# A change to a kernel

A Trainium2 kernel in Tile. Each change is traced through the code before it is run; then its result is given, and at the end why.

## The inputs

From the reference program:

~~~python
D_MODEL = 1024
BATCH = 1
SEQ = 512
DEPTH = 2
GRID_W = 64
CTX_LEN = 256
HEAD_DIM = 64
N_Q_HEADS = 8
N_KV_HEADS = 2
ATTN_WIDTH = N_Q_HEADS * HEAD_DIM
KV_WIDTH = 2 * N_KV_HEADS * HEAD_DIM
CONV_CH = D_MODEL - ATTN_WIDTH
CONF_K = 31
ROPE_AXIS_DIM = HEAD_DIM // 2
ROPE_THETA = 10000.0
Q_BLOCK = 128
EVEN_IN = ATTN_WIDTH + KV_WIDTH + 2 * CONV_CH
SC_K = 3
N_EXPERTS = 16
EC_CAPACITY = 2
EXPERT_FF = 1024
N_MOD = 6
EPS = 1e-6
N_EVEN = (DEPTH + 1) // 2
N_ODD = DEPTH // 2
kernel_name = "hybrid_attn_conformer_shortconv_ec_moe_dit"
_drawn_inputs = setup_inputs
def setup_inputs(seed: int = 0) -> dict:
    key = jax.random.key(seed)
    ks = iter(jax.random.split(key, 32))
    def nrm(shape, s):
        return jax.random.normal(next(ks), shape, jnp.float32) * s
    def gain(shape):
        return 1.0 + nrm(shape, 0.1)
    L, D, E, F = DEPTH, D_MODEL, N_EXPERTS, EXPERT_FF
    return {
        "x": nrm((BATCH, SEQ, D), 1.0),
        "c": nrm((BATCH, D), 1.0),
        "ctx": nrm((BATCH, CTX_LEN, D), 1.0),
        "c_ctx": nrm((D,), 1.0),
        "ada_w": nrm((L, D, N_MOD * D), 0.5 * D ** -0.5),
        "ada_b": nrm((L, N_MOD * D), 0.1),
        "norm1_g": gain((L, D)),
        "norm2_g": gain((L, D)),
        "ev_w_in": nrm((N_EVEN, D, EVEN_IN), D ** -0.5),
        "ev_q_g": gain((N_EVEN, HEAD_DIM)),
        "ev_k_g": gain((N_EVEN, HEAD_DIM)),
        "ev_conv_w": nrm((N_EVEN, CONF_K, CONV_CH), CONF_K ** -0.5),
        "ev_conv_b": nrm((N_EVEN, CONV_CH), 0.02),
        "ev_ln_g": gain((N_EVEN, CONV_CH)),
        "ev_ln_b": nrm((N_EVEN, CONV_CH), 0.02),
        "ev_w_out": nrm((N_EVEN, ATTN_WIDTH + CONV_CH, D), (ATTN_WIDTH + CONV_CH) ** -0.5),
        "sc_w_in": nrm((N_ODD, D, 3 * D), D ** -0.5),
        "sc_conv_w": nrm((N_ODD, SC_K, D), SC_K ** -0.5),
        "sc_w_out": nrm((N_ODD, D, D), D ** -0.5),
        "moe_w_r": nrm((L, D, E), D ** -0.5),
        "moe_w_gate": nrm((L, E, D, F), D ** -0.5),
        "moe_w_up": nrm((L, E, D, F), D ** -0.5),
        "moe_w_down": nrm((L, E, F, D), F ** -0.5),
        "final_g": gain((D,)),
    }
def setup_inputs(seed=0):
    import zlib
    import numpy as np
    out = dict(_drawn_inputs(seed))
    spreads = {}
    factors = {'ctx': 5.438,
     'ev_q_g': 8.0,
     'ev_k_g': 8.0,
     'ev_conv_b': 8.0,
     'ev_ln_g': 2.944,
     'ev_ln_b': 8.0}
    for name, (base, spread) in spreads.items():
        noise = np.random.default_rng([zlib.crc32(name.encode()), seed]).standard_normal(out[name].shape)
        drawn = base * np.exp(spread * noise) if base else spread * noise
        out[name] = jnp.asarray(drawn.astype(out[name].dtype))
    for name, factor in factors.items():
        out[name] = (out[name] * factor).astype(out[name].dtype)
    return out
~~~

## The kernel

This version passes the check below.

~~~python
from contextlib import ExitStack
import concourse.bass as bass
import concourse.tile as tile
from concourse import mybir
from concourse.masks import make_identity
from concourse._compat import with_exitstack
F32 = mybir.dt.float32
F32R = mybir.dt.float32r
I32 = mybir.dt.int32
U32 = mybir.dt.uint32
AF = mybir.ActivationFunctionType
OP = mybir.AluOpType
AX = mybir.AxisListType
D = 1024
S = 512
KD = D // 128
NT = S // 128
NCTX = 2
NE = 16
EPS = 1e-6
TAPS = 31
PADW = 544
@with_exitstack
def backbone(ctx, tc, x, c, cx, c_ctx, ada_w, ada_b, norm1_g, norm2_g, ev_w_in, ev_q_g, ev_k_g,
             ev_conv_w, ev_conv_b, ev_ln_g, ev_ln_b, ev_w_out, sc_w_in, sc_conv_w, sc_w_out,
             moe_w_r, moe_w_gate, moe_w_up, moe_w_down, final_g, rope_cos, rope_sin, out):
    nc = tc.nc
    pe, act, dve, pool = nc.tensor, nc.scalar, nc.vector, nc.gpsimd
    ctx.enter_context(tc.manual_schedule())
    keep = ctx.enter_context(tc.tile_pool(name="keep", bufs=1))
    ringp = ctx.enter_context(tc.tile_pool(name="ringp", bufs=4))
    bigp = ctx.enter_context(tc.tile_pool(name="bigp", bufs=9))
    wp = ctx.enter_context(tc.tile_pool(name="wp", bufs=3))
    tp = ctx.enter_context(tc.tile_pool(name="tp", bufs=11))
    pp = ctx.enter_context(tc.tile_pool(name="pp", bufs=5))
    sp = ctx.enter_context(tc.tile_pool(name="sp", bufs=4))
    psum = ctx.enter_context(tc.tile_pool(name="psum", bufs=1, space=bass.MemoryType.PSUM))
    cnt = [0]
    def nm(p):
        cnt[0] += 1
        return f"{p}{cnt[0]}"
    def T(shape, dt=F32):
        return tp.tile(shape, dt, tag="t", name=nm("t"))
    def BIG(shape, dt=F32):
        return bigp.tile(shape, dt, tag="big", name=nm("big"))
    def W(shape, dt=F32):
        return wp.tile(shape, dt, tag="w", name=nm("w"))
    def P3(shape, dt=F32):
        return pp.tile(shape, dt, tag="p", name=nm("p"))
    def C4(shape, dt=F32):
        return tp.tile(shape, dt, tag="t", name=nm("t"))
    def RING(shape):
        return ringp.tile(shape, F32, tag="ring", name=nm("ring"))
    slots = [0]
    def SLOT(shape):
        slots[0] += 1
        i = (slots[0] - 1) % 14
        return RING(shape) if i < 4 else W(shape) if i < 7 else BIG(shape)
    def PA(shape):
        return psum.tile(shape, F32, tag="pa", name=nm("pa"), bufs=2)
    def PB(shape):
        return psum.tile(shape, F32, tag="pb", name=nm("pb"), bufs=4)
    def SM(shape, dt=F32, tag="sm", bufs=24):
        return sp.tile(shape, dt, tag=tag, name=nm("sm"), bufs=bufs)
    def K(shape, name, dt=F32):
        return keep.tile(shape, dt, tag=name, name=name)
    def bcast_rows(src, n):
        return bass.AP(tensor=src.tensor, offset=src.offset, ap=[[0, 128], [1, n]])
    hall = K([128, NT, D], "hall")
    h = [hall[:, t] for t in range(NT)]
    for t in range(NT):
        nc.sync.dma_start(h[t], x[0, t * 128:(t + 1) * 128, :])
    va = T([128, 128])
    act.dma_start(va[0:96], ada_b.rearrange("l (j p) -> (l j) p", p=128))
    act.dma_start(va[96:112], norm1_g.rearrange("l (j p) -> (l j) p", p=128))
    act.dma_start(va[112:128], norm2_g.rearrange("l (j p) -> (l j) p", p=128))
    vb = T([128, 128])
    act.dma_start(vb[36:44], c.rearrange("l (j p) -> (l j) p", p=128))
    act.dma_start(vb[44:52], c_ctx.rearrange("(j p) -> j p", p=128))
    act.dma_start(vb[0:4], ev_conv_b.rearrange("l (j p) -> (l j) p", p=128))
    act.dma_start(vb[4:8], ev_ln_g.rearrange("l (j p) -> (l j) p", p=128))
    act.dma_start(vb[8:12], ev_ln_b.rearrange("l (j p) -> (l j) p", p=128))
    act.dma_start(vb[12:36], sc_conv_w.rearrange("l k (j p) -> (l k j) p", p=128))
    vc = T([128, 128])
    act.dma_start(vc[0:124], ev_conv_w.rearrange("l k (j p) -> (l k j) p", p=128))
    qkg = K([128, 128], "qkg")
    pool.dma_start(qkg[:, 0:64], bcast_rows(ev_q_g, 64))
    pool.dma_start(qkg[:, 64:128], bcast_rows(ev_k_g, 64))
    cst = K([128, 2, NT, 32], "cst")
    pool.dma_start(cst[:, 0], rope_cos.rearrange("(t p) f -> p t f", p=128))
    pool.dma_start(cst[:, 1], rope_sin.rearrange("(t p) f -> p t f", p=128))
    wr = K([128, 2, KD, NE], "wr")
    for l in range(2):
        pool.dma_start(wr[:, l], moe_w_r[l].rearrange("(k p) e -> p k e", p=128))
    wra = K([128, KD, 32], "wra")
    pool.memset(wra, 0.0)
    ident = K([128, 128], "ident")
    make_identity(nc, ident)
    ones = K([128, 128], "ones")
    dve.memset(ones, 1.0)
    G5 = K([128, D], "G5")
    iota = K([128, S], "iota")
    pool.iota(iota, pattern=[[1, S]], base=0, channel_multiplier=0, allow_small_or_imprecise_dtypes=True)
    def vec_T(src, n, name):
        p = PB([128, 128])
        pe.transpose(p[:, 0:n], src[0:n, :], ident[0:n, 0:n])
        dst = K([128, n], name)
        dve.tensor_copy(dst, p[:, 0:n])
        return dst
    vbT = vec_T(vb, 52, "vbT")
    vaT = vec_T(va, 128, "vaT")
    vcT = vec_T(vc, 124, "vcT")
    csil = K([128, KD, 32], "csil")
    dve.memset(csil, 0.0)
    act.activation(csil[:, :, 0], vbT[:, 36:44], AF.Silu)
    act.activation(csil[:, :, 1], vbT[:, 44:52], AF.Silu)
    mT = [[K([128, 48], f"mT{l}{b}") for b in range(2)] for l in range(2)]
    def ada_finish(l, r, ps):
        st = T([128, 4, 128])
        act.copy(st, ps.rearrange("p (a b) -> p a b", b=128))
        pt = PB([128, 4, 4, 32])
        for cb in range(4):
            pe.transpose(pt[:, cb], st[:, cb, :], ident)
        for b in range(2 if l == 0 and r == 0 else 1):
            dve.tensor_tensor(
                mT[l][b][:, r * 16:(r + 1) * 16].rearrange("p (g a) -> p a g", a=4),
                pt[:, :, :, b],
                vaT[:, l * 48 + r * 16:l * 48 + (r + 1) * 16].rearrange("p (g a) -> p a g", a=4),
                op=OP.add)
    def ada_chunk(l, r, k):
        w = RING([128, 2048])
        nc.sync.dma_start(w, ada_w[l, k * 128:(k + 1) * 128, r * 2048:(r + 1) * 2048])
        return w
    def ada_vec_steps(l, rounds):
        for r in rounds:
            acc = [C4([128, 512]) for _ in range(4)]
            for k in range(KD):
                w = ada_chunk(l, r, k)
                for g in range(4):
                    wg = w[:, g * 512:(g + 1) * 512]
                    if k == 0:
                        dve.tensor_scalar(acc[g], wg, csil[:, k, 0:1], None, op0=OP.mult)
                    else:
                        dve.scalar_tensor_tensor(acc[g], wg, csil[:, k, 0:1], acc[g], op0=OP.mult, op1=OP.add)
                yield
            yield
            ps = PB([128, 512])
            for g in range(4):
                pe.matmul(ps[32 * g:32 * g + 32, :], ones[:, 0:32], acc[g], start=True, stop=True,
                          tile_position=(0, 32 * g))
            ada_finish(l, r, ps)
    def ada_steps(jobs, ahead):
        ws = {}
        ps = None
        for i, (l, r, k) in enumerate(jobs):
            for n in range(i, min(i + ahead + 1, len(jobs))):
                if n not in ws:
                    ws[n] = ada_chunk(*jobs[n])
            w = ws.pop(i)
            if k == 0:
                ps = PB([128, 512])
            for g in range(4):
                pe.matmul(ps[32 * g:32 * g + 32, :], csil[:, k, :], w[:, g * 512:(g + 1) * 512],
                          start=(k == 0), stop=(k == KD - 1), tile_position=(0, 32 * g))
            if k == KD - 1:
                ada_finish(l, r, ps)
            yield
    def mod_scale(l, b, g0, s0, name):
        a = K([128, KD], name)
        dve.scalar_tensor_tensor(a, mT[l][b][:, s0 * 8:s0 * 8 + 8], 1.0, vaT[:, g0:g0 + 8],
                                 op0=OP.add, op1=OP.mult)
        return a
    def row_bcast(col, dst):
        for half in range(2):
            p = PB([128, 4, 128])
            for j in range(4):
                dg = T([128, 128])
                dve.tensor_scalar(dg, ident, col[:, half * 4 + j:half * 4 + j + 1], None, op0=OP.mult)
                pe.matmul(p[:, j], ones, dg, start=True, stop=True)
            act.copy(dst[half], p.rearrange("p a b -> p (a b)"))
    def gate_rows(l):
        G2 = [C4([128, 512]) for _ in range(2)]
        row_bcast(mT[l][0][:, 16:24], G2)
        return G2
    def router_setup(l):
        a2 = mod_scale(l, 0, 112 + l * 8, 4, f"a2_{l}")
        sh2 = mT[l][0][:, 24:32]
        for k in range(KD):
            pool.tensor_scalar(wra[:, k, 0:NE], wr[:, l, k], a2[:, k:k + 1], None, op0=OP.mult)
        pc = PB([128, NE])
        for k in range(KD):
            pe.matmul(pc, sh2[:, k:k + 1].to_broadcast([128, 128]), wr[:, l, k], start=(k == 0), stop=(k == KD - 1))
        cb = SM([128, NE])
        dve.tensor_copy(cb, pc)
        return a2, sh2, cb
    def newton(v, ss, inv, n):
        dve.tensor_scalar(v, ss, inv, EPS, op0=OP.mult, op1=OP.add)
        ii = SM([128, n], I32, tag=f"nt{n}", bufs=4)
        dve.tensor_scalar(ii, v.bitcast(I32), 1, None, op0=OP.logical_shift_right)
        y = SM([128, n], tag=f"nt{n}", bufs=4)
        dve.tensor_scalar(y.bitcast(I32), ii, -1.0, float(0x5F3759DF), op0=OP.mult, op1=OP.add)
        dve.tensor_scalar(v, v, -0.5, None, op0=OP.mult)
        t = SM([128, n], tag=f"nt{n}", bufs=4)
        for _ in range(3):
            dve.tensor_tensor(t, y, y, op=OP.mult)
            dve.tensor_tensor(t, t, v, op=OP.mult)
            dve.scalar_tensor_tensor(y, t, 1.5, y, op0=OP.add, op1=OP.mult)
        return y
    def rms_rstd(tiles):
        n = len(tiles)
        ss = SM([128, n])
        for i, a in enumerate(tiles):
            junk = PA([128, D])
            act.activation(junk, a, AF.Square, accum_out=ss[:, i:i + 1])
        v = SM([128, n], tag=f"nt{n}", bufs=4)
        return newton(v, ss, 1.0 / D, n)
    def normalise(tiles, dst):
        rstd = rms_rstd(tiles)
        for i, a in enumerate(tiles):
            dve.tensor_scalar(dst[i], a, rstd[:, i:i + 1], None, op0=OP.mult)
    def split(hi, lo, src):
        act.copy(hi, src)
        pool.tensor_tensor(lo, src, hi.bitcast(F32), op=OP.subtract)
    def norm_T(xr, n, a, sh, hi, lo, hook=None, ks=range(KD), lag=2):
        w = n * 128
        for k in ks:
            p = PB([128, w])
            for t in range(n):
                pe.transpose(p[:, t * 128:(t + 1) * 128], xr[t][:, k * 128:(k + 1) * 128], ident)
            f = T([128, w])
            act.activation(f, p, AF.Identity, scale=a[:, k:k + 1], bias=sh[:, k:k + 1])
            dve.tensor_copy(hi(k), f)
            (pool if k % 2 else dve).tensor_tensor(lo(k), f, hi(k).bitcast(F32), op=OP.subtract)
            if hook and k >= lag:
                hook(k - lag)
        if hook:
            for k in range(KD - lag, KD):
                hook(k)
    def mm3(o, terms, first=True, last=True):
        n = len(terms)
        for i, (ah, al, bh, bl) in enumerate(terms):
            pe.matmul(o, ah, bh, start=first and i == 0, stop=False)
            pe.matmul(o, ah, bl, start=False, stop=False)
            pe.matmul(o, al, bh, start=False, stop=last and i == n - 1)
    def load_piece(src, c0, slot=None):
        w = (slot or RING)([128, KD, 256])
        nc.sync.dma_start(w, src[:, c0:c0 + 256].rearrange("(k p) n -> p k n", p=128))
        return w
    def split_cols(w, j):
        hl = W([128, 2, KD, 128], F32R)
        split(hl[:, 0], hl[:, 1], w[:, :, j * 128:(j + 1) * 128])
        return hl[:, 0], hl[:, 1]
    def split_rows(w, kh):
        hl = W([128, 2, 4, 256], F32R)
        split(hl[:, 0], hl[:, 1], w[:, kh * 4:(kh + 1) * 4, :])
        return hl[:, 0], hl[:, 1]
    def run_units(units, ahead=2, done=None):
        done = done or {}
        for i in range(min(ahead, len(units))):
            if i not in done:
                done[i] = units[i][0]()
        for i, (_, run) in enumerate(units):
            if i + ahead < len(units):
                done[i + ahead] = units[i + ahead][0]()
            run(done.pop(i))
    def chan_mm(p, w, Hh, Hl, mid=None):
        for kh in range(2):
            mm3(p, [(w[0][:, k], w[1][:, k], Hh[k], Hl[k]) for k in range(kh * 4, kh * 4 + 4)],
                first=(kh == 0), last=(kh == 1))
            if kh == 0 and mid:
                mid()
    def tok_mm(p, w, kh, Zh, Zl, n, mid=None):
        for t in range(n):
            ts_ = slice(t * 128, (t + 1) * 128)
            mm3(p[:, t], [(Zh[kh * 4 + k][:, ts_], Zl[kh * 4 + k][:, ts_], w[0][:, k], w[1][:, k])
                          for k in range(4)], first=(kh == 0 and t % 2 == 0), last=(kh == 1 and t % 2 == 1))
    xr = [BIG([128, 2, D]) for _ in range(2)]
    xr1 = [xr[t // 2][:, t % 2] for t in range(NT)]
    normalise(h, xr1)
    for _ in ada_steps([(0, 0, k) for k in range(KD)], 0):
        pass
    adas = ada_steps([(0, r, k) for r in (1, 2) for k in range(KD)] + [(1, 0, k) for k in range(KD)], 2)
    def fill(n):
        for _ in range(n):
            next(adas, None)
    a1 = mod_scale(0, 0, 96, 1, "a1_0")
    ac = mod_scale(0, 1, 96, 1, "ac_0")
    win = ev_w_in[0]
    pu0 = load_piece(win, 768, BIG)
    pg0 = load_piece(win, 1280, BIG)
    hc = BIG([128, 2, D])
    nc.sync.dma_start(hc, cx[0].rearrange("(t p) d -> p t d", p=128))
    hch = [hc[:, t] for t in range(NCTX)]
    hnh = [BIG([128, 4, S], F32R) for _ in range(2)]
    hnl = [BIG([128, 4, S], F32R) for _ in range(2)]
    Hh = [hnh[k // 4][:, k % 4] for k in range(KD)]
    Hl = [hnl[k // 4][:, k % 4] for k in range(KD)]
    raws = {"u0": pu0, "g0": pg0}
    first = {}
    def first_mm(p, w):
        def f(k):
            mm3(p, [(w[0][:, k], w[1][:, k], Hh[k], Hl[k])], first=(k == 0), last=(k == KD - 1))
        return f
    first[0] = split_cols(raws["u0"], 0)
    first_p = PB([128, S])
    norm_T(xr1, NT, a1, mT[0][0][:, 0:8], lambda k: Hh[k], lambda k: Hl[k], first_mm(first_p, first[0]))
    gpads = [None] * 4
    accs = [None] * 4
    def conv_steps():
        for j in range(4):
            while gpads[j] is None:
                yield
            pair = [C4([128, S]), C4([128, S])]
            gp = gpads[j]
            accs[j] = pair[0]
            dve.tensor_scalar(pair[0], gp[:, 0:S], vcT[:, j:j + 1], vbT[:, j:j + 1], op0=OP.mult, op1=OP.add)
            dve.tensor_scalar(pair[1], gp[:, 1:1 + S], vcT[:, 4 + j:5 + j], None, op0=OP.mult)
            yield
            for k in range(2, TAPS):
                acc = pair[k % 2]
                dve.scalar_tensor_tensor(acc, gp[:, k:k + S], vcT[:, k * 4 + j:k * 4 + j + 1], acc,
                                         op0=OP.mult, op1=OP.add)
                yield
            dve.tensor_tensor(pair[0], pair[0], pair[1], op=OP.add)
            yield
    conv = conv_steps()
    def taps(n):
        for _ in range(n):
            next(conv, None)
    qt = BIG([128, NT, 512])
    kvt = BIG([128, NT + NCTX, 256])
    ck = {}
    def need(name, c0):
        def f():
            raws[name] = load_piece(win, c0)
        return f
    def glu_units(j):
        def run_u(w):
            if j == 0:
                ck["u"] = first_p
                return
            ck["u"] = PB([128, S])
            chan_mm(ck["u"], w, Hh, Hl)
        def run_g(w):
            psg = PB([128, S])
            chan_mm(psg, w, Hh, Hl)
            sg = T([128, S])
            act.activation(sg, psg, AF.Sigmoid)
            gp = gpads[j] = C4([128, PADW])
            pool.memset(gp[:, 0:15], 0.0)
            pool.memset(gp[:, 15 + S:PADW], 0.0)
            dve.tensor_tensor(gp[:, 15:15 + S], ck["u"], sg, op=OP.mult)
        return [(lambda: split_cols(raws[f"u{j // 2}"], j % 2), run_u),
                (lambda: split_cols(raws[f"g{j // 2}"], j % 2), run_g)]
    def ctx_prep():
        xc = BIG([128, 2, D])
        xc1 = [xc[:, t] for t in range(NCTX)]
        normalise(hch, xc1)
        ck["h"] = BIG([128, KD, 256], F32R)
        ck["l"] = BIG([128, KD, 256], F32R)
        def flip_ctx(k):
            norm_T(xc1, NCTX, ac, mT[0][1][:, 0:8], lambda k: ck["h"][:, k], lambda k: ck["l"][:, k], ks=[k])
        return [lambda k=k: flip_ctx(k) for k in range(KD)]
    def kv_unit(kh):
        def run(w):
            if kh == 0:
                ck["p"] = PA([128, NT, 256])
                ck["c"] = PA([128, NCTX, 256])
            tok_mm(ck["p"], w, kh, Hh, Hl, NT)
            tok_mm(ck["c"], w, kh, [ck["h"][:, k] for k in range(KD)], [ck["l"][:, k] for k in range(KD)], NCTX)
            if kh == 1:
                act.copy(kvt[:, 0:NT], ck["p"])
                act.copy(kvt[:, NT:NT + NCTX], ck["c"])
        return (lambda: split_rows(raws["kv"], kh), run)
    def q_unit(i, kh):
        def run(w):
            if kh == 0:
                ck["p"] = PA([128, NT, 256])
            tok_mm(ck["p"], w, kh, Hh, Hl, NT)
            if kh == 1:
                act.copy(qt[:, :, i * 256:(i + 1) * 256], ck["p"])
        return (lambda: split_rows(raws[f"q{i}"], kh), run)
    rs = {}
    def head_rstd(tag, srcs, nhead):
        n = len(srcs) * nhead
        ss = SM([128, n], tag=f"ss{tag}", bufs=1)
        for t, a in enumerate(srcs):
            sq = T([128, nhead, 64])
            act.activation(sq, a.rearrange("p (a b) -> p a b", b=64), AF.Square)
            dve.tensor_reduce(ss[:, t * nhead:(t + 1) * nhead], sq, axis=AX.X, op=OP.add)
        vv = SM([128, n], tag=f"nt{tag}", bufs=1)
        rs[tag] = SM([128, n], tag=f"rs{tag}", bufs=1)
        dve.tensor_copy(rs[tag], newton(vv, ss, 1.0 / 64, n))
    def k_stats():
        head_rstd("k", [kvt[:, t, 0:128] for t in range(NT + NCTX)], 2)
    def q_stats(half):
        head_rstd(f"q{half}", [qt[:, t, half * 256:(half + 1) * 256] for t in range(NT)], 4)
    tabs = []
    def rope_tables():
        for i in range(2):
            tb = G5[:, i * 512:(i + 1) * 512].rearrange("p (a b c) -> p a b c", a=4, b=NT)
            g1 = qkg[:, i * 64:i * 64 + 32]
            g2 = qkg[:, i * 64 + 32:i * 64 + 64]
            for n_, (cs, g) in enumerate(((0, g1), (1, g2), (0, g2), (1, g1))):
                pool.tensor_tensor(tb[:, n_], cst[:, cs], g[:, None, :].to_broadcast([128, NT, 32]), op=OP.mult)
            tabs.append(tb)
    def rope(x1, x2, tb, u, d1, d2):
        pool.tensor_tensor(u[0], x1, tb[0], op=OP.mult)
        pool.tensor_tensor(u[1], x2, tb[1], op=OP.mult)
        pool.tensor_tensor(u[2], x2, tb[2], op=OP.mult)
        pool.tensor_tensor(u[3], x1, tb[3], op=OP.mult)
        pool.tensor_tensor(d1, u[0], u[1], op=OP.subtract)
        pool.tensor_tensor(d2, u[2], u[3], op=OP.add)
    KA = BIG([128, 2, (NT + NCTX) * 128], F32R)
    KB = BIG([128, 2, (NT + NCTX) * 128], F32R)
    dve.tensor_copy(KB[64:96], ones[64:96, 0:1][:, :, None].to_broadcast([32, 2, (NT + NCTX) * 128]))
    QT = [BIG([128, 4, S], F32R) for _ in range(2)]
    NK = NT + NCTX
    def k_prep():
        kn = P3([128, NK, 2, 64])
        dve.tensor_tensor(kn, kvt[:, :, 0:128].rearrange("p t (a b) -> p t a b", b=64),
                          rs["k"].rearrange("p (t a) -> p t a", a=2)[:, :, :, None].to_broadcast([128, NK, 2, 64]),
                          op=OP.mult)
        kr = P3([128, NK, 2, 64])
        dve.tensor_tensor(kr[:, NT:].rearrange("p t a b -> p (t a) b"), kn[:, NT:].rearrange("p t a b -> p (t a) b"),
                          qkg[:, 64:128][:, None, :].to_broadcast([128, 2 * NCTX, 64]), op=OP.mult)
        for a in range(2):
            u = T([128, 4, NT, 32])
            rope(kn[:, 0:NT, a, 0:32], kn[:, 0:NT, a, 32:64], [tabs[1][:, i] for i in range(4)],
                 [u[:, i] for i in range(4)], kr[:, 0:NT, a, 0:32], kr[:, 0:NT, a, 32:64])
        def halves_k(t):
            k2 = T([128, 2, 2, 2, 64], F32R)
            src = kr[:, t][:, :, None, :].to_broadcast([128, 2, 2, 64])
            dve.tensor_copy(k2[:, :, 0], src)
            dve.tensor_tensor(k2[:, :, 1], src, k2[:, :, 0].bitcast(F32), op=OP.subtract)
            return lambda: flip_k(t, k2)
        def flip_k(t, k2):
            p = PB([128, 2, 2, 128])
            for kv in range(2):
                for i in range(2):
                    pe.transpose(p[:, kv, i], k2[:, kv, i].bitcast(F32).rearrange("p a b -> p (a b)"), ident)
            act.copy(KA[:, :, t * 128:(t + 1) * 128], p[:, :, 0])
            act.copy(KB[0:64, :, t * 128:(t + 1) * 128], p[0:64, :, 1])
        return [lambda t=t: halves_k(t) for t in range(NK)]
    def q_prep(t, half):
        hs = slice(half * 4, half * 4 + 4)
        qq = P3([128, 2, 4, 64])
        qn, qr = qq[:, 0], qq[:, 1]
        dve.tensor_tensor(qn, qt[:, t].rearrange("p (a b) -> p a b", b=64)[:, hs],
                          rs[f"q{half}"][:, t * 4:t * 4 + 4][:, :, None].to_broadcast([128, 4, 64]), op=OP.mult)
        u = T([128, 4, 4, 32])
        rope(qn[:, :, 0:32], qn[:, :, 32:64], [tabs[0][:, i, t][:, None, :].to_broadcast([128, 4, 32]) for i in range(4)],
             [u[:, i] for i in range(4)], qr[:, :, 0:32], qr[:, :, 32:64])
        def halves_q():
            q2 = T([128, 4, 2, 64], F32R)
            dve.tensor_copy(q2[:, :, 0], qr)
            dve.tensor_tensor(q2[:, :, 1], qr, q2[:, :, 0].bitcast(F32), op=OP.subtract)
            return lambda: flip_q(q2)
        def flip_q(q2):
            p = PB([128, 4, 128])
            for i in range(4):
                pe.transpose(p[:, i], q2[:, i].bitcast(F32).rearrange("p a b -> p (a b)"), ident)
            act.copy(QT[half][:, :, t * 128:(t + 1) * 128], p)
        return halves_q
    units = (glu_units(0) + glu_units(1) + [kv_unit(0), kv_unit(1), q_unit(0, 0), q_unit(0, 1)] + glu_units(2)
             + [q_unit(1, 0), q_unit(1, 1)] + glu_units(3))
    later = []
    def advance(limit=None):
        todo = later[:limit]
        del later[:len(todo)]
        new = []
        for f in todo:
            g = f()
            if g:
                new += g if isinstance(g, list) else [g]
        later.extend(new)
    hooks = {0: [need("kv", 512), ctx_prep], 1: [need("q0", 0), rope_tables], 3: [need("u1", 1024)],
             4: [need("g1", 1536)], 5: [k_stats, k_prep], 6: [need("q1", 256)],
             7: [lambda: q_stats(0), lambda: q_prep(0, 0), lambda: q_prep(1, 0)],
             8: [lambda: q_prep(2, 0), lambda: q_prep(3, 0)],
             10: [lambda: score(0, 0, 0)],
             11: [lambda: score(0, 0, 1), lambda: score(0, 0, 2), lambda: q_stats(1)],
             12: [lambda: score(0, 0, 3), lambda: score(0, 1, 0), lambda: score(0, 1, 1),
                  lambda: q_prep(0, 1), lambda: q_prep(1, 1)],
             13: [lambda: score(0, 1, 2), lambda: score(0, 1, 3), lambda: max_rows(0)]}
    TU = [9] * 9 + [6, 5, 3, 2, 2]
    def wrap(i, u):
        def run(w):
            fill(1)
            u[1](w)
            advance(4)
            for f in hooks.get(i, []):
                g = f()
                if g:
                    later.extend(g if isinstance(g, list) else [g])
            taps(TU[i])
        return (u[0], run)
    def ln_steps():
        pm = PB([128, S])
        for j in range(4):
            pe.matmul(pm, ones, accs[j], start=(j == 0), stop=(j == 3))
        yield
        pv = None
        for j in range(4):
            dve.scalar_tensor_tensor(accs[j], pm, -1.0 / S, accs[j], op0=OP.mult, op1=OP.add)
            if j % 2:
                yield
        pv = PB([128, NT])
        for j in range(4):
            sq = T([128, S])
            act.activation(sq, accs[j], AF.Square)
            for t in range(NT):
                pe.matmul(pv[:, t:t + 1], sq[:, t * 128:(t + 1) * 128], ones[:, 0:1], start=(j == 0 and t == 0),
                          stop=(j == 3 and t == 3))
            yield
        rstd = newton(SM([128, NT], tag="nt4", bufs=4), pv, 1.0 / S, NT)
        yield
        yy = PB([128, S])
        for t in range(NT):
            dg = T([128, 128])
            dve.tensor_scalar(dg, ident, rstd[:, t:t + 1], None, op0=OP.mult)
            pe.matmul(yy[:, t * 128:(t + 1) * 128], ones, dg, start=True, stop=True)
        yield
        for j in range(4):
            dve.tensor_tensor(accs[j], accs[j], yy, op=OP.mult)
            yield
        yield "tail"
        for j in range(4):
            act.activation(accs[j], accs[j], AF.Silu, scale=vbT[:, 4 + j:5 + j], bias=vbT[:, 8 + j:9 + j])
            act.copy(gh[:, j], accs[j])
            dve.tensor_tensor(gl[:, j], accs[j], gh[:, j].bitcast(F32), op=OP.subtract)
    ln = ln_steps()
    NP = 4
    mm = [K([128, NT, 32], f"mm{i}") for i in range(2)]
    for m_ in mm:
        pool.memset(m_, 0.0)
    msk = K([128, 2], "msk")
    pool.memset(msk, 0.0)
    pool.memset(msk[64:68, 1:2], 1.0)
    pool.memset(msk[64:66, 1:2], 0.0)
    pool.memset(msk[64:66, 0:1], 1.0)
    mx, sb, qb, pts, pos, acc = {}, {}, {}, {}, {}, {}
    def score(pr, n_, t):
        hh = 2 * pr + n_
        g = hh // 4
        ts_ = slice(t * 128, (t + 1) * 128)
        if n_ == 0 and t == 0:
            mx[pr] = SM([128, 2, 2, NT], bufs=2, tag="mx")
            if pr == 0:
                dve.memset(mx[pr], -3.0e38)
        def mm2(o, ks_):
            pe.matmul(o, QT[g][:, hh % 4, ts_], KA[:, g, ks_], start=True, stop=False)
            pe.matmul(o, QT[g][0:64, hh % 4, ts_], KB[0:64, g, ks_], start=False, stop=True)
        if pr == 0:
            s_ = PA([128, 2, S])
            sf = s_.rearrange("p a b -> p (a b)")[:, 0:NK * 128]
            mm2(sf[:, 0:S], slice(0, S))
            mm2(sf[:, S:NK * 128], slice(S, NK * 128))
            dve.tensor_reduce(mx[pr][:, n_, 0, t:t + 1], sf, axis=AX.X, op=OP.max)
            return
        sa = PB([128, S])
        mm2(sa, slice(0, S))
        dve.tensor_reduce(mx[pr][:, n_, 0, t:t + 1], sa, axis=AX.X, op=OP.max)
        if t % 2 == 0:
            sb[hh] = PB([128, 2, 256])
        mm2(sb[hh][:, t % 2], slice(S, NK * 128))
        if t % 2:
            dve.tensor_reduce(mx[pr][:, n_, 1, t - 1:t + 1], sb[hh], axis=AX.X, op=OP.max)
    def max_rows(pr):
        m_ = mm[pr % 2]
        v = mx[pr]
        dve.tensor_tensor(v[:, :, 0], v[:, :, 0], v[:, :, 1], op=OP.max)
        hi = m_[:, :, 0:4].rearrange("p t (n w) -> p n w t", w=2)
        dve.tensor_scalar(hi[:, :, 0].bitcast(F32R), v[:, :, 0], -1.0, None, op0=OP.mult)
        dve.scalar_tensor_tensor(hi[:, :, 1].bitcast(F32R), v[:, :, 0], -1.0, hi[:, :, 0], op0=OP.mult,
                                 op1=OP.subtract)
        p = PB([128, S])
        for t in range(NT):
            pe.matmul(p[64:96, t * 128:(t + 1) * 128], m_[:, t], ident, start=True, stop=True, tile_position=(0, 64))
        for n_ in range(2):
            hh = 2 * pr + n_
            qb[hh] = T([128, S], F32R)
            act.copy(qb[hh][0:64], QT[hh // 4][0:64, hh % 4].bitcast(F32))
            act.activation(qb[hh][64:96], p[64:96], AF.Copy, scale=msk[64:96, n_:n_ + 1])
    def score_T(pr, kt):
        g = pr // 2
        ks_ = slice(kt * 128, (kt + 1) * 128)
        p = PA([128, 2, S])
        for n_ in range(2):
            hh = 2 * pr + n_
            pe.matmul(p[:, n_], KA[:, g, ks_], QT[g][:, hh % 4], start=True, stop=False)
            pe.matmul(p[:, n_], KB[0:96, g, ks_], qb[hh][0:96], start=False, stop=True)
        pts[pr, kt] = P3([128, 2, S])
        act.activation(pts[pr, kt], p, AF.Exp, scale=0.125)
    def apply_v(pr, kt):
        g = pr // 2
        if kt == 0:
            pos[pr] = PB([128, S])
            acc[pr] = P3([128, 2, S])
        po = pos[pr]
        pt = pts[pr, kt]
        for n_ in range(2):
            pe.matmul(po[64 * n_:64 * n_ + 64], kvt[:, kt, 128 + g * 64:192 + g * 64], pt[:, n_],
                      start=(kt == 0), stop=(kt == NK - 1), tile_position=(0, 64 * n_))
        if kt:
            pool.tensor_tensor(acc[pr], pts[pr, 0] if kt == 1 else acc[pr], pt, op=OP.add)
        if kt == NK - 1:
            pos[pr] = T([128, S])
            act.copy(pos[pr], po)
    rws = {}
    def attn_sums(pr):
        sums = PB([128, NT, 2])
        for t in range(NT):
            for n_ in range(2):
                pe.matmul(sums[:, t, n_:n_ + 1], acc[pr][:, n_, t * 128:(t + 1) * 128], ones[:, 0:1], start=True,
                          stop=True)
        rinv = SM([128, NT, 2], tag="rinv", bufs=2)
        dve.reciprocal(rinv, sums)
        rws[pr] = T([128, NT, 2, 64])
        act.copy(rws[pr], rinv[:, :, :, None].to_broadcast([128, NT, 2, 64]))
    def attn_out(pr):
        rr = PB([128, S])
        for t in range(NT):
            pe.matmul(rr[:, t * 128:(t + 1) * 128], rws[pr][:, t].rearrange("p a b -> p (a b)"), ident, start=True,
                      stop=True)
        o = T([128, S])
        dve.tensor_tensor(o, pos[pr], rr, op=OP.mult)
        act.copy(mh[:, pr], o)
        dve.tensor_tensor(ml[:, pr], o, mh[:, pr].bitcast(F32), op=OP.subtract)
    run_units([wrap(i, u) for i, u in enumerate(units)], done=first)
    mh = BIG([128, 4, S], F32R)
    ml = BIG([128, 4, S], F32R)
    gh = BIG([128, 4, S], F32R)
    gl = BIG([128, 4, S], F32R)
    NM = NP * NK
    wout = {}
    plan = {}
    def at(m, f, *args):
        plan.setdefault(m, []).append((f, args))
    for pr in range(NP):
        if pr == 0:
            at(pr * NK + NK + 1, attn_sums, pr)
            at(pr * NK + NK + 2, attn_out, pr)
            continue
        for i, o_ in enumerate((-8, -7, -7, -6, -5, -5, -4, -3)):
            at(pr * NK + o_, score, pr, i // 4, i % 4)
        at(pr * NK - 2, max_rows, pr)
        at(pr * NK + NK + 1, attn_sums, pr)
        at(pr * NK + NK + 2, attn_out, pr)
    def woven(m):
        advance(2)
        if m < 11:
            taps(2)
            fill(1)
        if m == 11:
            taps(124)
        if m >= 11 and "tail" not in wout:
            if next(ln) == "tail":
                wout["tail"] = True
        if m == 15:
            wout["G2"] = gate_rows(0)
        if m == 16:
            wout["r"] = router_setup(0)
        if m == 18:
            wout[0] = load_piece(ev_w_out[0], 0)
            wout[1] = load_piece(ev_w_out[0], 256)
            wout["s"] = {n_: split_rows(wout[n_], 0) for n_ in range(2)}
    for m in range(-2, NM + 3):
        if -1 <= m < NM - 1:
            score_T((m + 1) // NK, (m + 1) % NK)
        for f, args in plan.get(m, ()):
            f(*args)
        if m in (0, 1):
            later.append(q_prep(m + 2, 1))
        if 0 <= m < NM:
            apply_v(m // NK, m % NK)
            woven(m)
    fill(48)
    for _ in ln:
        pass
    def out_proj(l, wout, zh, zl, ow, G2, before=(), done=None):
        ssp = SM([128, 4, NT], tag="ssp", bufs=1)
        pa = {}
        ps = {}
        def unit(i, kh):
            def prep():
                if i not in ow:
                    ow[i] = load_piece(wout, i * 256)
                return split_rows(ow[i], kh)
            def run(w):
                cs = slice(i * 256, (i + 1) * 256)
                if kh == 0:
                    pa[i] = PA([128, NT, 256])
                tok_mm(pa[i], w, kh, zh, zl, NT)
                for f, j in after.get((i, kh), ()):
                    f(j)
                if kh == 0:
                    return
                o = [T([128, 2, 256]) for _ in range(2)]
                for th in range(2):
                    dve.tensor_tensor(o[th], pa[i][:, 2 * th:2 * th + 2],
                                      G2()[i // 2][:, (i % 2) * 256:(i % 2) * 256 + 256][:, None, :].to_broadcast([128, 2, 256]), op=OP.mult)
                    dve.tensor_tensor(hall[:, 2 * th:2 * th + 2, cs], hall[:, 2 * th:2 * th + 2, cs], o[th],
                                      op=OP.add)
                    for t in (2 * th, 2 * th + 1):
                        act.activation(o[th][:, t % 2], h[t][:, cs], AF.Square, accum_out=ssp[:, i, t:t + 1])
            return prep, run
        hT = {}
        def logits_flip(i):
            for k in (2 * i, 2 * i + 1):
                p = PB([128, S])
                for t in range(NT):
                    pe.transpose(p[:, t * 128:(t + 1) * 128], h[t][:, k * 128:(k + 1) * 128], ident)
                hT[k] = T([128, S])
                (act.copy if k % 2 else dve.tensor_copy)(hT[k], p)
        def logits_mm(i):
            if i == 0:
                ps["l"] = PB([128, 128])
            pl = ps["l"]
            for k in (2 * i, 2 * i + 1):
                for t in range(NT):
                    pe.matmul(pl[32 * t:32 * t + 32, :], wra[:, k], hT[k][:, t * 128:(t + 1) * 128],
                              start=(k == 0), stop=(k == KD - 1), tile_position=(0, 32 * t))
        after = {(1, 1): [(logits_flip, 0)], (2, 0): [(logits_mm, 0), (logits_flip, 1)], (3, 0): [(logits_mm, 1)],
                 (3, 1): [(logits_flip, 2)]}
        run_units(list(before) + [unit(i, kh) for i0 in (0, 2) for kh in range(2) for i in (i0, i0 + 1)], done=done)
        logits_mm(2)
        logits_flip(3)
        logits_mm(3)
        return ssp, ps["l"]
    zh = [mh[:, k] for k in range(4)] + [gh[:, k] for k in range(4)]
    zl = [ml[:, k] for k in range(4)] + [gl[:, k] for k in range(4)]
    route0 = out_proj(0, ev_w_out[0], zh, zl, {0: wout[0], 1: wout[1]}, lambda: wout["G2"],
                      done=wout["s"])
    def moe(l, setup, route):
        a2, sh2, cb = setup
        ssp, pl = route
        lg = T([128, 128])
        act.copy(lg, pl)
        pt = PB([128, NT, 32])
        pe.transpose(pt.rearrange("p a b -> p (a b)"), lg, ident)
        ss = SM([128, NT])
        dve.tensor_reduce(ss, ssp.rearrange("p a b -> p b a"), axis=AX.X, op=OP.add)
        rstd = newton(SM([128, NT], tag="nt4", bufs=4), ss, 1.0 / D, NT)
        lt = SM([128, NT, NE], tag="af", bufs=2)
        dve.tensor_tensor(lt, pt[:, :, 0:NE], rstd[:, :, None].to_broadcast([128, NT, NE]), op=OP.mult)
        dve.tensor_tensor(lt, lt, cb[:, None, :].to_broadcast([128, NT, NE]), op=OP.add)
        mx = SM([128, NT])
        dve.tensor_reduce(mx, lt, axis=AX.X, op=OP.max)
        af = SM([128, NT, NE], tag="af", bufs=2)
        dve.tensor_tensor(af, lt, mx[:, :, None].to_broadcast([128, NT, NE]), op=OP.subtract)
        act.activation(af, af, AF.Exp)
        sm = SM([128, NT])
        dve.tensor_reduce(sm, af, axis=AX.X, op=OP.add)
        rc = SM([128, NT])
        dve.reciprocal(rc, sm)
        dve.tensor_tensor(af, af, rc[:, :, None].to_broadcast([128, NT, NE]), op=OP.mult)
        pq = PB([128, S])
        for t in range(NT):
            pe.transpose(pq[0:NE, t * 128:(t + 1) * 128], af[:, t], ident)
        work = [T([128, S]) for _ in range(2)]
        dve.tensor_copy(work[0][0:NE], pq[0:NE])
        xr = [BIG([128, 2, D]) for _ in range(2)]
        xr2 = [xr[t // 2][:, t % 2] for t in range(NT)]
        for t in range(NT):
            act.activation(xr2[t], h[t], AF.Copy, scale=rstd[:, t:t + 1])
        gd = SM([128, 128], tag="gd", bufs=2)
        ix = SM([128, 64], U32, tag="ix", bufs=1)
        idd = SM([128, 128], tag="gd", bufs=2)
        for r in range(8):
            g8 = gd[0:NE, r * 8:(r + 1) * 8]
            src, dst = work[r % 2][0:NE], work[1 - r % 2][0:NE]
            dve.max(out=g8, in_=src)
            if r < 7:
                dve.match_replace(out=dst, in_to_replace=g8, in_values=src, imm_value=-1.0)
            dve.max_index(out=ix[0:NE, r * 8:(r + 1) * 8], in_max=g8, in_values=src)
        dve.tensor_copy(gd[0:NE, 64:128], gd[0:NE, 0:64])
        dve.tensor_copy(idd[0:NE, 0:64], ix[0:NE])
        dve.tensor_copy(idd[0:NE, 64:128], ix[0:NE])
        pg = PB([128, 2, NE])
        pe.transpose(pg[:, 0], gd[0:NE], ident[0:NE, 0:NE])
        pe.transpose(pg[:, 1], idd[0:NE], ident[0:NE, 0:NE])
        gateT = SM([128, NE], tag="gateT", bufs=1)
        dve.tensor_copy(gateT, pg[:, 0])
        isel = SM([128, NE // 2], tag="isel", bufs=1)
        pgi = pg[:, 1].rearrange("p (a b) -> p a b", b=2)
        dve.tensor_copy(isel[0:64], pgi[0:64, :, 0])
        dve.tensor_copy(isel[64:128], pgi[64:128, :, 1])
        def gather(pair):
            C = P3([128, S])
            dve.tensor_scalar(C, iota, isel[:, pair:pair + 1], None, op0=OP.is_equal)
            pp_ = PB([128, NT, 128])
            for t in range(NT):
                pe.transpose(pp_[:, t], C[:, t * 128:(t + 1) * 128], ident)
            Pm = T([128, NT, 128])
            act.copy(Pm, pp_)
            pa = PA([128, KD, 128])
            xs = [C4([128, 4, 128]) for _ in range(2)]
            def part(ks):
                for k in ks:
                    for t in range(NT):
                        pe.matmul(pa[:, k], xr2[t][:, k * 128:(k + 1) * 128], Pm[:, t],
                                  start=(t == 0), stop=(t == NT - 1))
                for k in ks:
                    dve.tensor_scalar(xs[k // 4][:, k % 4], pa[:, k], a2[:, k:k + 1], sh2[:, k:k + 1],
                                      op0=OP.mult, op1=OP.add)
            return C, xs, part
        def scatter(C, ys):
            for t in range(NT):
                for dh in range(2):
                    ds = slice(dh * 512, (dh + 1) * 512)
                    p = PB([128, 512])
                    pe.matmul(p, C[:, t * 128:(t + 1) * 128], ys[dh], start=True, stop=True)
                    dve.tensor_tensor(h[t][:, ds], h[t][:, ds], p, op=OP.add)
        def chunks(src, e):
            for kk in range(0, KD, 2):
                w = SLOT([128, 2, D])
                nc.sync.dma_start(w, src[l, e, kk * 128:(kk + 2) * 128, :].rearrange("(k p) n -> p k n", p=128))
                for k in (kk, kk + 1):
                    yield k, w[:, k - kk]
        def halves(ps, lhs, w, k):
            for f in range(2):
                pe.matmul(ps[64 * f:64 * f + 64, :], lhs, w[:, f * 512:(f + 1) * 512], start=(k == 0),
                          stop=(k == KD - 1), tile_position=(0, 64 * f))
        cur = gather(0)
        cur[2](range(0, 2))
        cur[2](range(2, 4))
        prev = None
        for pair in range(NE // 2):
            C, xs, part = cur
            ys = [T([128, 512]) for _ in range(2)]
            for par in range(2):
                e = pair * 2 + par
                ps_ = slice(par * 64, par * 64 + 64)
                pgu = []
                for src in (moe_w_gate, moe_w_up):
                    ps = PB([128, 512])
                    for k, w in chunks(src, e):
                        if e == 0 and src is moe_w_gate and k in (2, 4):
                            part(range(k + 2, k + 4))
                        halves(ps, xs[k // 4][:, k % 4, ps_], w, k)
                    pgu.append(ps)
                sl = T([128, 512])
                act.activation(sl, pgu[0], AF.Silu)
                hid = T([128, 4, 128])
                dve.tensor_tensor(hid, sl.rearrange("p (a b) -> p a b", b=128),
                                  pgu[1].rearrange("p (a b) -> p a b", b=128), op=OP.mult)
                if e == 0:
                    row_bcast(mT[l][0][:, 40:48], [G5[:, 0:512], G5[:, 512:1024]])
                if par == 0 and prev is not None:
                    scatter(*prev)
                if par == 1 and pair + 1 < NE // 2:
                    cur = gather(pair + 1)
                    cur[2](range(KD))
                ph = PB([128, 4, 128])
                for j in range(4):
                    pe.transpose(ph[:, j], hid[:, j], ident)
                hT = P3([128, 4, 128])
                act.copy(hT, ph)
                po = PB([128, 512])
                for k, w in chunks(moe_w_down, e):
                    halves(po, hT[:, k % 4, (k // 4) * 64:(k // 4) * 64 + 64], w, k)
                for dh in range(2):
                    hs = slice(64 * dh, 64 * dh + 64)
                    ds = slice(dh * 512, (dh + 1) * 512)
                    dve.scalar_tensor_tensor(ys[dh][ps_], po[hs], gateT[hs, e:e + 1],
                                             G5[hs, ds], op0=OP.mult, op1=OP.mult)
            prev = (C, ys)
        scatter(*prev)
    moe(0, wout["r"], route0)
    praw = {}
    for i in range(3):
        praw[i] = load_piece(sc_w_in[0], (D, 2 * D, 0)[i], BIG)
    a1 = mod_scale(1, 0, 104, 1, "a1_1")
    xr = [BIG([128, 2, D]) for _ in range(2)]
    xr1 = [xr[t // 2][:, t % 2] for t in range(NT)]
    first = {0: split_cols(praw[0], 0)}
    normalise(h, xr1)
    hnh = [BIG([128, 4, S], F32R) for _ in range(2)]
    hnl = [BIG([128, 4, S], F32R) for _ in range(2)]
    Hh = [hnh[k // 4][:, k % 4] for k in range(KD)]
    Hl = [hnl[k // 4][:, k % 4] for k in range(KD)]
    first_p = PB([128, S])
    norm_T(xr1, NT, a1, mT[1][0][:, 0:8], lambda k: Hh[k], lambda k: Hl[k], first_mm(first_p, first[0]))
    zhb = [None] * 2
    zlb = [None] * 2
    ada1 = ada_vec_steps(1, range(1, 3))
    cur = {}
    class Z:
        def __init__(self, buf):
            self.buf = buf
        def __getitem__(self, k):
            return self.buf[k // 4][:, k % 4]
    zh, zl = Z(zhb), Z(zlb)
    def sc_unit(j, i):
        def prep():
            if j % 2 == 0 and j:
                praw[i] = load_piece(sc_w_in[0], (D, 2 * D, 0)[i] + (j // 2) * 256)
            return split_cols(praw[i], j % 2)
        def run(w):
            if j or i:
                p = PB([128, S])
                chan_mm(p, w, Hh, Hl)
            else:
                p = first_p
            next(ada1, None)
            if i == 0:
                cur["c"] = T([128, S])
                act.copy(cur["c"], p)
            elif i == 1:
                gp = C4([128, PADW])
                pool.memset(gp[:, 0:1], 0.0)
                pool.memset(gp[:, 1 + S:2 + S], 0.0)
                dve.tensor_tensor(gp[:, 1:1 + S], cur["c"], p, op=OP.mult)
                y = cur["y"] = T([128, S])
                dve.tensor_scalar(y, gp[:, 0:S], vbT[:, 12 + j:13 + j], None, op0=OP.mult)
                for k in (1, 2):
                    dve.scalar_tensor_tensor(y, gp[:, k:k + S], vbT[:, 12 + k * 8 + j:13 + k * 8 + j], y,
                                             op0=OP.mult, op1=OP.add)
            else:
                if j % 4 == 0:
                    zhb[j // 4] = BIG([128, 4, S], F32R)
                    zlb[j // 4] = BIG([128, 4, S], F32R)
                y = cur["y"]
                dve.tensor_tensor(y, y, p, op=OP.mult)
                act.copy(zh[j], y)
                dve.tensor_tensor(zl[j], y, zh[j].bitcast(F32), op=OP.subtract)
            if (j, i) == (6, 2):
                for _ in ada1:
                    pass
                cur["G2"] = gate_rows(1)
                cur["r"] = router_setup(1)
        return prep, run
    route1 = out_proj(1, sc_w_out[0], zh, zl, {}, lambda: cur["G2"],
                      before=[sc_unit(j, i) for j in range(KD) for i in range(3)], done=first)
    moe(1, cur["r"], route1)
    fg = BIG([128, D])
    pool.dma_start(fg, bcast_rows(final_g, D))
    rstd = rms_rstd(h)
    for t in range(NT):
        o = BIG([128, D])
        dve.scalar_tensor_tensor(o, h[t], rstd[:, t:t + 1], fg, op0=OP.mult, op1=OP.mult)
        nc.sync.dma_start(out[0, t * 128:(t + 1) * 128, :], o)
_INS = ['x', 'c', 'ctx', 'c_ctx', 'ada_w', 'ada_b', 'norm1_g', 'norm2_g', 'ev_w_in', 'ev_q_g', 'ev_k_g',
        'ev_conv_w', 'ev_conv_b', 'ev_ln_g', 'ev_ln_b', 'ev_w_out', 'sc_w_in', 'sc_conv_w', 'sc_w_out',
        'moe_w_r', 'moe_w_gate', 'moe_w_up', 'moe_w_down', 'final_g', 'rope_cos', 'rope_sin']
_OUTS = [((1, 512, 1024), 'float32')]
def _rope_tables():
    import numpy as _np
    f = _np.float32
    pos = _np.arange(S)
    row, col = (pos // 64).astype(f), (pos % 64).astype(f)
    inv = _np.power(f(10000.0), -_np.arange(0, 32, 2).astype(f) / f(32)).astype(f)
    ang = _np.concatenate([row[:, None] * inv, col[:, None] * inv], axis=-1).astype(f)
    return _np.cos(ang).astype(f), _np.sin(ang).astype(f)
def kernel(**inputs):
    import numpy as _np
    import concourse.bacc as _bacc
    import concourse.tile as _tile
    from concourse import mybir as _mybir
    from concourse.bass_utils import run_bass_kernel_spmd as _run
    inputs = dict(inputs)
    inputs['rope_cos'], inputs['rope_sin'] = _rope_tables()
    nc = _bacc.Bacc("TRN2", target_bir_lowering=False, num_devices=1)
    arrays, args = {}, []
    for name in _INS:
        a = _np.ascontiguousarray(inputs[name])
        arrays[f"in_{name}_dram"] = a
        args.append(nc.dram_tensor(f"in_{name}_dram", a.shape, _mybir.dt.from_np(a.dtype), kind="ExternalInput").ap())
    for i, (shape, dtype) in enumerate(_OUTS):
        dt = _mybir.dt.from_np(_np.dtype(dtype))
        args.append(nc.dram_tensor(f"out_{i}_dram", shape, dt, kind="ExternalOutput").ap())
    with _tile.TileContext(nc) as tc:
        backbone(tc, *args)
    r = _run(nc, [arrays], core_ids=[0])
    got = tuple(r.results[0][f"out_{i}_dram"] for i in range(len(_OUTS)))
    return got[0]
~~~

## The check

Each version is built for the chip and then run in the instruction-level simulator with its race detector on. The run must end, and the outputs must be finite and agree with the reference within bounds. A version can fail by a data race, a semaphore race, a deadlock, NaN or inf, wrong values, a read of memory that it has not written, or a refusal by the build. The simulator fills memory that was never written with NaN and refuses most reads of bytes that still belong to an earlier tile. Tile gives a tile its slot at its first write; tiles of one tag take their slots in the order in which the code first writes them, while other ready work may be reordered; a deadlock over slots is found when the kernel is built. The race detector takes semaphore waits and drains, with what follows from them, as order. Queue order serves between TensorE's matmuls and transposes, except in the row-tile case below; on another engine it does not order a compute instruction's write after an earlier compute instruction's read, whatever the distance. It also counts as data races, when nothing orders them, two engines on one PSUM bank and 32-partition quadrant, reads included; two matmuls from different row tiles of one tiling mode into one bank and quadrant; and two Pool instructions in which different Q7 cores both read or both write the same 16 partitions, the cores being counted from each operand's start partition. A wait on an engine's compute instruction covers its earlier compute instructions. Most reads of SBUF or PSUM bytes last written under another tensor's name are refused, padding included.

## Change 1, to the kernel above

~~~diff
--- before.py
+++ after.py
@@ -483,7 +483,7 @@
              12: [lambda: score(0, 0, 3), lambda: score(0, 1, 0), lambda: score(0, 1, 1),
                   lambda: q_prep(0, 1), lambda: q_prep(1, 1)],
              13: [lambda: score(0, 1, 2), lambda: score(0, 1, 3), lambda: max_rows(0)]}
-    TU = [9] * 9 + [6, 5, 3, 2, 2]
+    TU = [9] * 9 + [8, 7, 5, 4, 3]
     def wrap(i, u):
         def run(w):
             fill(1)
@@ -499,27 +499,36 @@
         pm = PB([128, S])
         for j in range(4):
             pe.matmul(pm, ones, accs[j], start=(j == 0), stop=(j == 3))
+        mean = T([128, S])
+        act.copy(mean, pm)
         yield
-        pv = None
         for j in range(4):
-            dve.scalar_tensor_tensor(accs[j], pm, -1.0 / S, accs[j], op0=OP.mult, op1=OP.add)
+            dve.scalar_tensor_tensor(accs[j], mean, -1.0 / S, accs[j], op0=OP.mult, op1=OP.add)
             if j % 2:
                 yield
-        pv = PB([128, NT])
-        for j in range(4):
-            sq = T([128, S])
-            act.activation(sq, accs[j], AF.Square)
-            for t in range(NT):
-                pe.matmul(pv[:, t:t + 1], sq[:, t * 128:(t + 1) * 128], ones[:, 0:1], start=(j == 0 and t == 0),
-                          stop=(j == 3 and t == 3))
+        sqs = T([128, S]), T([128, S])
+        pvs = SM([128, 2, NT], tag="pvs", bufs=1)
+        for i in range(2):
+            pv = PB([128, NT])
+            for j in range(2):
+                act.activation(sqs[j], accs[2 * i + j], AF.Square)
+                for t in range(NT):
+                    pe.matmul(pv[:, t:t + 1], sqs[j][:, t * 128:(t + 1) * 128], ones[:, 0:1],
+                              start=(j == 0 and t == 0), stop=(j == 1 and t == 3))
+            dve.tensor_copy(pvs[:, i], pv)
             yield
+        pv = SM([128, NT])
+        dve.tensor_tensor(pv, pvs[:, 0], pvs[:, 1], op=OP.add)
         rstd = newton(SM([128, NT], tag="nt4", bufs=4), pv, 1.0 / S, NT)
         yield
-        yy = PB([128, S])
+        py = PB([128, S])
+        dg = T([128, NT, 128])
+        dve.tensor_tensor(dg, ident[:, None, :].to_broadcast([128, NT, 128]),
+                          rstd[:, :, None].to_broadcast([128, NT, 128]), op=OP.mult)
         for t in range(NT):
-            dg = T([128, 128])
-            dve.tensor_scalar(dg, ident, rstd[:, t:t + 1], None, op0=OP.mult)
-            pe.matmul(yy[:, t * 128:(t + 1) * 128], ones, dg, start=True, stop=True)
+            pe.matmul(py[:, t * 128:(t + 1) * 128], ones, dg[:, t], start=True, stop=True)
+        yy = T([128, S])
+        act.copy(yy, py)
         yield
         for j in range(4):
             dve.tensor_tensor(accs[j], accs[j], yy, op=OP.mult)
@@ -649,12 +658,13 @@
         at(pr * NK + NK + 2, attn_out, pr)
     def woven(m):
         advance(2)
-        if m < 11:
+        if m < 12:
             taps(2)
+        if 1 <= m < 9:
             fill(1)
-        if m == 11:
+        if m == 12:
             taps(124)
-        if m >= 11 and "tail" not in wout:
+        if m >= 12 and "tail" not in wout:
             if next(ln) == "tail":
                 wout["tail"] = True
         if m == 15:
~~~

### Trace

1. The hunks in the diff's order.
 - `TU` tail goes from `[6,5,3,2,2]` to `[8,7,5,4,3]`: pacing of `conv`, tag "t".
 - `ln_steps`: `pm` is copied to `mean` (tag "t").
 - Squares go to two "t" tiles `sqs`; two `PB` groups are copied to `pvs` (new tag, bufs=1) and summed into `pv` (tag "sm").
 - `dg` becomes one [128,4,128] tile; `py` is copied to `yy` (tag "t").
 - `woven`: `taps(2)` for m<12, `fill(1)` for m=1..8, `taps(124)` at m=12, `ln` from m=12.

2. Does `conv` finish before `ln` reads `accs`? Each channel yields 1+29+1=31 times. Channel 0 starts in unit 1 and channels 0 and 1 end in unit 7 (62 steps of 63). Channel 2 waits for `gpads[2]`, set in unit 9 before its `taps`. It then has 8, 15, 20, 24, 27 steps after units 9..13, 29 after m=0 and 31 after m=1. Channel 3 runs m=2..11 for 20 steps, and `taps(124)` at m=12 runs the rest before `next(ln)`. All four `accs` are written in time.

3. Does `ln` run past its end inside `woven`? Yields: mean 1, subtraction 2, squares 2, newton 1, `yy` 1, products 4, making 11; the twelfth is "tail". m=12..23 is twelve calls, so "tail" is returned at m=23. No StopIteration arises, and `for _ in ln` runs the final block, after `gh` and `gl` exist.

4. Are the modulation rows ready with fewer fills? There are 24 jobs. Units give 14 fills and m=1..8 give 8, total 22. Jobs 0..15 are r=1 and r=2 of layer 0, finished at m=2. `gate_rows(0)` at m=15 reads columns 16:24, and `router_setup(0)` at m=16 reads 24:40: written. Jobs 22 and 23, of layer 1, run in `fill(48)`, before `mod_scale(1, ...)`.

5. That leaves the ada `ps` open from m=3 (17th fill) to `fill(48)`. Do four `PB` slots suffice?
 - m=11: `ps`, `po` of pair 1, open `sb`, new `sa`: 4. The reduce frees `sa`, then `sb` closes before the t=2 pair opens.
 - m=12: after score t=3, `ps`, `po` of pair 2, `pm`: 3; `pm` is freed by the copy to `mean`.
 - m=13: `attn_sums(1)` makes `ps`, `po`, `sums`: 3.
 - m=14: `sb` open with `ps` and `po`: 3; that `ln` step takes no `PB`.
 - m=15, 16: `sb` closed; `pv` and then row or router tiles come one at a time: 3.
 - m=18: `ps`, `po` of pair 3, `py`: 3.
 - `fill(48)`: `ps` and `pt`: 2.
 The holds of old `pm` and `yy` across yields are gone, so the count never exceeds 4.

6. Is the ring of four enough? Job 21 at m=8 has already loaded chunks 22 and 23, both held. At m=18 two `load_piece` calls take two more: exactly 4. `fill(48)` loads nothing new and frees two before `out_proj` loads pieces 2 and 3.

7. Tag "t" has 11 slots and the change adds holders.
 - m=1: `accs` 0,1, channel 2's pair, two gpads (6), `qb` 2, `q2` 2: 10. The r=2 `st` now comes at m=2, after both flips: 3 `accs`, channel 3's `acc` and second tile, `gp`, `qb` 2, `st`: 9.
 - m=7: 6, `qb` 2, `pos`, `rws`: 10. m=8: `rws` is last read before `o` is written, so again 10.
 - m=14: `accs` 4, `qb` 2, `mean`, `pos`, `o`: 9.
 - m=15: `accs` 4, `qb` 2, `sqs` 2, `G2[0]`, a row `dg`: 10.
 - m=16: `score_T(2,5)` comes before `max_rows(3)`, so old `qb` goes first: 4+2+2+2=10.
 - m=18: `accs` 4, `qb` 2, `G2` 2, `pos[2]`, `dg`: 10; `dg` is read by its matmuls before `yy` is written: 10.
 - m=19: 4+2+2, `pos[2]`, `yy`, `rws[2]`: 11.
 - m=20: a naive count with `o` is 12. But the `rr` matmuls, the last readers of `rws[2]`, come before the write of `o`, and `rr` needs only PSUM. So 11 again, exactly full, no cycle.
 - m=22: `yy` ends. m=23: `pos[3]` enters with fewer live.

8. Values and bits. In each `pv` group the first matmul has start=True; the Trainium skill's PSUM page says this clears bits over the bank in the written quadrants, so the other columns overwrite first and add on j=1. Channels 0,1 and 2,3 are squared, and `pvs[:,0]+pvs[:,1]` is the full sum, read after both copies. The four `py` matmuls write disjoint columns and never accumulate, so the repeated bit clearing is harmless.

9. Operands. The new `dg` product has two SBUF inputs from partition 0, shapes [128,4,128] by stride-0 broadcasts; `dg[:, t]` is ident scaled by rstd t. The `mean` and `yy` copies are ScalarE reads of PSUM with fp32 SBUF output, legal by the same page. Reuse of `sqs[j]` at i=1 is a ScalarE write after a TensorE read of one tile, an access pair Tile tracks and waits on. `newton` gets SBUF `pv`; its four nt4 tiles fit bufs=4, with no other nt4 user until `rstd` is consumed at m=18.

10. Space in bytes: ring 32768, big 73728, w 24576, t 11×2176=23936, p 20480, together 175488. `keep` comes to about 31.4 thousand, `sp` about 5.0 thousand. The total is near 211.9 thousand against about 208 KiB, and `pvs` adds 32. The new "t" tiles are 2048 bytes, below the 2176 of PADW, so the slots do not grow. It closes.

11. Weighing: no fault was met. The riskiest new access is the write of `o` in `attn_out(2)` at m=20 while `yy` is held; it is closed by the `rr` matmul line reading `rws[pr]` for the last time beforehand. The long-held ada `ps` is second, closed by `act.copy(mean, pm)` and `act.copy(yy, py)`. The forecast is a pass.

Verdict before the run: it passes the check (chance of passing: 88 in 100).

### Result

The version passed the check.

## Why change 1 passed

A near version deadlocked:

~~~text
DeadlockException: Deadlock detected!
Tile ring426_2541 (needed by I-2542, InstDMACopy from kernel.py::247) is waiting for a slot of tag 'ring' of pool 'ringp' (bufs=4); all of that tag's slots are held by ring308_1913, ring315_1947, ring387_2275, ring388_2277.
Tile pb346_2095 (needed by I-2096, InstMatmult from kernel.py::552) is waiting for a slot of tag 'pb' of pool 'psum' (bufs=4); all of that tag's slots are held by pb277_1769, pb336_2048, pb338_2063, pb345_2092.
If the tiles on a line above must be live at the same time, raise bufs= for their tag or give some of them another tag.
  line 974, in kernel: with _tile.TileContext(nc) as tc:
~~~

From that version to this one:

~~~diff
--- before.py
+++ after.py
@@ -500,25 +500,34 @@
         for j in range(4):
             pe.matmul(pm, ones, accs[j], start=(j == 0), stop=(j == 3))
+        mean = T([128, S])
+        act.copy(mean, pm)
         yield
-        pv = None
         for j in range(4):
-            dve.scalar_tensor_tensor(accs[j], pm, -1.0 / S, accs[j], op0=OP.mult, op1=OP.add)
+            dve.scalar_tensor_tensor(accs[j], mean, -1.0 / S, accs[j], op0=OP.mult, op1=OP.add)
             if j % 2:
                 yield
-        pv = PB([128, NT])
-        for j in range(4):
-            sq = T([128, S])
-            act.activation(sq, accs[j], AF.Square)
-            for t in range(NT):
-                pe.matmul(pv[:, t:t + 1], sq[:, t * 128:(t + 1) * 128], ones[:, 0:1], start=(j == 0 and t == 0),
-                          stop=(j == 3 and t == 3))
+        sqs = T([128, S]), T([128, S])
+        pvs = SM([128, 2, NT], tag="pvs", bufs=1)
+        for i in range(2):
+            pv = PB([128, NT])
+            for j in range(2):
+                act.activation(sqs[j], accs[2 * i + j], AF.Square)
+                for t in range(NT):
+                    pe.matmul(pv[:, t:t + 1], sqs[j][:, t * 128:(t + 1) * 128], ones[:, 0:1],
+                              start=(j == 0 and t == 0), stop=(j == 1 and t == 3))
+            dve.tensor_copy(pvs[:, i], pv)
             yield
+        pv = SM([128, NT])
+        dve.tensor_tensor(pv, pvs[:, 0], pvs[:, 1], op=OP.add)
         rstd = newton(SM([128, NT], tag="nt4", bufs=4), pv, 1.0 / S, NT)
         yield
-        yy = PB([128, S])
+        py = PB([128, S])
+        dg = T([128, NT, 128])
+        dve.tensor_tensor(dg, ident[:, None, :].to_broadcast([128, NT, 128]),
+                          rstd[:, :, None].to_broadcast([128, NT, 128]), op=OP.mult)
         for t in range(NT):
-            dg = T([128, 128])
-            dve.tensor_scalar(dg, ident, rstd[:, t:t + 1], None, op0=OP.mult)
-            pe.matmul(yy[:, t * 128:(t + 1) * 128], ones, dg, start=True, stop=True)
+            pe.matmul(py[:, t * 128:(t + 1) * 128], ones, dg[:, t], start=True, stop=True)
+        yy = T([128, S])
+        act.copy(yy, py)
         yield
         for j in range(4):
~~~

The easiest place to break is tag "pb", which has four slots. `if 1 <= m < 9:` leaves the fills at 14+8=22 of 24. So the layer-1 `ps`, opened by the 17th fill at m=3, stays open until `fill(48)`.

At m=13, `score(3,1,1)` needs a `sa` while `ps`, the pair 2 `po` and the open `sb` are held. That makes exactly four. A held `pm` would make five. The line that prevents it is `act.copy(mean, pm)`, issued at m=12: the subtractions at m=13 and m=14 then read `mean`.

The near version has the same pacing but subtracts from `pm` itself. Its message gives pb277, pb336, pb338 and pb345 as holders, with pb346 waiting in a matmul. Counting `nm` calls from m=12 gives `po`=336, `acc`=337, `pm`=338. At m=13 come `p` and `pts` (339, 340), `sums`, `rinv` and `rws` (341 to 343), `sa`=344, `sb`=345, `sa`=346. pb277 is likely the ada `ps`.

The reads that would free `pm` come behind the blocked score. The ring line is likely a consequence: two ada chunks and two `wout` pieces hold the four slots. The passing kernel kept `pm` safely because its 14+11 fills closed `ps` earlier. The holders come from the message, and that a tile gets its slot at its first write comes from the check.

On a chip. No chip run of this version is shown, and a pass in the simulator leaves that open.

The trace in hindsight. The forecast was right. Step 5 decided it: it counted the long-held ada `ps` and closed the case on "The holds of old `pm` and `yy` across yields are gone". One entry is false: "m=13: `attn_sums(1)` makes `ps`, `po`, `sums`: 3". The plan also puts `score(3,1,0)` and `score(3,1,1)` at m=13, so the peak is `ps`, `po`, `sb`, `sa`: 4. That is the very place where the near version blocked. Its bound "the count never exceeds 4" still holds. Step 11 ranked the tag "t" write of `o` above the "pb" risk. The result settles the build-time slot doubts of steps 5 to 7 and the space sum of step 10.

To carry over. When a change makes one PSUM accumulation group stay open longer, recount the tag's live tiles at every trip with all planned calls included, and where the count exceeds the tag's slots, copy a tile held across a yield out before it.
